# A change to a kernel

A Trainium2 kernel in raw Bass. Each change is traced through the code before it is run; then its result is given, and at the end why.

## The inputs

From the reference program:

~~~python
D_MODEL = 1024
BATCH = 1
SEQ = 256
DEPTH = 1
MLA_HEADS = 8
QK_NOPE_DIM = 64
QK_ROPE_DIM = 32
QK_HEAD_DIM = QK_NOPE_DIM + QK_ROPE_DIM
V_HEAD_DIM = 64
Q_LORA_RANK = 256
KV_LORA_RANK = 128
ROPE_THETA = 10000.0
Q_BLOCK = 128
MLA_OUT = MLA_HEADS * V_HEAD_DIM
MLA_IN = Q_LORA_RANK + KV_LORA_RANK + QK_ROPE_DIM
RWKV_HEADS = 8
RWKV_HEAD_DIM = 64
RWKV_DIM = RWKV_HEADS * RWKV_HEAD_DIM
DECAY_LORA = 64
ICLR_LORA = 64
VRES_LORA = 32
GATE_LORA = 128
RWKV_GN_EPS = 64e-5
RWKV_IN = 3 * RWKV_DIM + DECAY_LORA + ICLR_LORA + GATE_LORA
N_IN = MLA_IN + RWKV_IN
MIX_DIM = MLA_OUT + RWKV_DIM
N_EXPERTS = 32
TOP_K = 4
D_FF_EXPERT = D_MODEL
SWIGLU_LIMIT = 7.0
SWIGLU_ALPHA = 1.702
EXPERT_BLOCK = 128
DEEPNORM_ALPHA = (2 * DEPTH) ** 0.25
DEEPNORM_BETA = (8 * DEPTH) ** -0.25
LN_EPS = 1e-5
RMS_EPS = 1e-6
DEPTH_2 = 2
D_MIX = D_MODEL
HEAD_DIM = 64
FOX_WIDTH = D_MIX // 4
DIL_WIDTH = D_MIX // 4
HGRN_WIDTH = D_MIX // 2
FOX_HEADS = FOX_WIDTH // HEAD_DIM
HGRN_EXPAND = 128
def setup_inputs(seed=0):
    out = dict(first_inputs(seed))
    for name, value in second_inputs(seed + 1).items():
        if name != "x":
            out[name + "_2"] = value
    return out
def setup_inputs(seed=0):
    import zlib
    import numpy as np
    out = dict(_drawn_inputs(seed))
    spreads = {}
    factors = {'q_norm_g': 3.226,
     'kv_norm_g': 3.079,
     'mla_out_g': 2.913,
     'rwkv_w2': 4.918,
     'rwkv_a2': 3.145,
     'rwkv_k_k': 5.948,
     'rwkv_k_a': 5.257,
     'rwkv_gn_g': 4.098,
     'rwkv_gn_b': 4.517,
     'router_b': 3.451,
     'exp_b1': 7.83,
     'exp_b2': 5.177,
     'ffn1_norm_2': 4.718,
     'mix_norm_2': 4.033,
     'hgrn_lower_bounds_2': 32.443,
     'hgrn_out_norm_2': 24.764,
     'ffn2_norm_2': 5.658,
     'final_norm_2': 8.212}
    for name, (base, spread) in spreads.items():
        noise = np.random.default_rng([zlib.crc32(name.encode()), seed]).standard_normal(out[name].shape)
        drawn = base * np.exp(spread * noise) if base else spread * noise
        out[name] = jnp.asarray(drawn.astype(out[name].dtype))
    for name, factor in factors.items():
        out[name] = (out[name] * factor).astype(out[name].dtype)
    return out
~~~

## The kernel

This version passes the check below. Parts that the changes do not touch are left out, as marked.

~~~python
from contextlib import ExitStack
import numpy as np
import concourse.bass as bass
from concourse import mybir
ALU = mybir.AluOpType
ACT = mybir.ActivationFunctionType
F32 = mybir.dt.float32
F32R = mybir.dt.float32r
I32 = mybir.dt.int32
U8 = mybir.dt.uint8
AX_X = mybir.AxisListType.X
P = 128
T = 256
# ... lines 14 to 30 left out
SLOTS = 64
# ... lines 32 to 67 left out
def shape_constants():
    i = np.arange(P)
    f = np.float32
    base, rwkv = {}, {}
    base["ident"] = np.eye(P)
    base["ones"] = np.ones((P, P))
    base["heads64"] = (i[:, None] // 64 == i[None] // 64)
# ... lines 75 to 79 left out
    base["rot_dil"] = r
# ... lines 81 to 83 left out
    base["causal3"] = packed(np.where(k <= q, 0.0, NEG))
# ... lines 85 to 87 left out
    base["dilated3"] = packed(np.where(count > 0, 8.0 * np.log(np.maximum(count, 1)), NEG))
# ... lines 89 to 92 left out
    base["pick_head"] = sel.reshape(P, -1)
    base["before"] = (i[:, None] < i[None])
    base["slot"] = np.tile(np.arange(SLOTS), (P, 1))
# ... lines 96 to 99 left out
    base["freq_mla"] = col
# ... lines 101 to 105 left out
    base["freq_dil"] = col
    base["half_of"] = (i[:, None] // 32 % 2 == i[None] // 64)
    base["expert_of"] = (i[:, None] % 32 == np.arange(E)[None])
# ... lines 109 to 112 left out
    earlier = [(row // (2 * b) == col // (2 * b)) & (row % (2 * b) < b) & (col % (2 * b) >= b) for b in (1, 2, 4, 8, 16, 32)]
# ... lines 114 to 117 left out
    return base, rwkv, np.concatenate(levels, 1).astype(np.float32), np.stack(later + earlier, 1).astype(np.uint8)
# ... lines 119 to 125 left out
BASE_AT, BASE_N = columns(BASE_PARTS)
# ... lines 127 to 135 left out
def row_places(rows, base):
    at, out = base, {}
# ... lines 138 to 140 left out
    assert at - base <= P
    return out, at - base
# ... lines 143 to 147 left out
        self.engine, self.sem, self.own, self.count = engine, sem, own, {}
# ... lines 149 to 164 left out
    def sem(self, name):
        return self.pool[self.names.setdefault(name, len(self.names))]
# ... lines 167 to 173 left out
def build(nc, A, out, stop=None):
    with ExitStack() as ctx:
# ... lines 176 to 187 left out
        base = sb("base", [P, BASE_N])
# ... lines 189 to 195 left out
        psum = ctx.enter_context(nc.psum_tensor("bank", [P, 8, 512], F32))
        bank = [psum[:, i, :] for i in range(8)]
# ... lines 198 to 203 left out
        used = ctx.enter_context(nc.semaphore("ring_units_used"))
        used_down = ctx.enter_context(nc.semaphore("down_units_used"))
        loaded_odd = [ctx.enter_context(nc.semaphore(f"odd_slot_loaded{i}")) for i in range(8)]
        def const(name):
            at, n = BASE_AT[name]
            return base[:, at:at + n]
        ident, ones, heads64 = const("ident"), const("ones"), const("heads64")
        def par(name, c=0, n=1):
            return params[:, AT[name] + c:AT[name] + c + n]
        def slot3(k, c):
            return ring[:, k, :].rearrange("p (c n) -> p c n", c=c)
        def load_unit(sp, kind, n, src, c=None):
            u = UNIT[(kind, n)]
            if released_before(u):
                sp.wait_ge(used, released_before(u))
            slot = SLOT_OF[u]
            sp.dma_start(slot3(slot, c) if c else ring[:, slot, :], src).then_inc(loaded[slot], 16)
        def unit_ready(engine, kind, n):
            u = UNIT[(kind, n)]
# ... lines 223 to 228 stand in the diff
            for n in units:
                unit_ready(pe, f"ada{third}", n)
                for j in range(4):
                    ins = nc.tensor.matmul(b[32 * j:32 * j + 32, :], c_wide[:, n, :], ring[:, unit_slot(f"ada{third}", n), 512 * j:512 * j + 512],
                                           start=(n == 0), stop=(n == ADA_THIRD - 1), skip_group_check=True)
                ins.then_inc(used, 1)
            return ins
        def turned_columns(tiles):
            return tiles.rearrange("p (k j x) -> p j k x", k=4, j=4)[:, :, :, 0]
        def mod_third(third):
            at = 16 * third
            return (mod[:, at:at + 16].rearrange("p (j k) -> p j k", k=4),
                    par("ada_b", at, 16).rearrange("p (j k) -> p j k", k=4))
        def up_rows(e, k):
            return A["exp_w1"][0, e, P * k:P * k + 2 * P, :].rearrange("(p x) n -> p x n", x=2)
        def cols8(w, c0, n=256):
            return w[:, c0:c0 + n].rearrange("(c p) n -> p c n", p=P)
        block1 = ctx.enter_context(ExitStack())
        ps = sb("ps", [P, RWT, T], where=block1)
# ... lines 248 to 281 left out
        with ExitStack() as c1, Stage(nc, pool) as S:
# ... lines 283 to 321 left out
            def _(sp):
                sp.dma_start(rows[:, :, :], A["param_rows"].rearrange("(a p) d -> p a d", p=P)).then_inc(sem("rows_loaded"), 16)
                sp.dma_start(base[:, 0:FIRST], A["const_base"][:, 0:FIRST]).then_inc(sem("base_loaded"), 16)
# ... lines 325 to 328 left out
                for n in range(IN_UNITS):
                    at = 0 if n == 0 else 416 + 256 * (n - 1)
                    load_unit(sp, "in", n, cols8(A["w_in"][0], at), DC)
                    if n == 0:
                        sp.dma_start(base[:, FIRST:BASE_N], A["const_base"][:, FIRST:BASE_N]).then_inc(sem("tables_loaded"), 16)
# ... lines 334 to 456 left out
                        nc.vector.tensor_tensor(tab[own_rows, 0, :], k_rot[partner_rows, :], tab[partner_rows, 3, :], ALU.mult)
                        st.step(nc.vector.tensor_tensor(k_rot[own_rows, :], k_rot[own_rows, :], tab[own_rows, 2, :], ALU.mult))
                        st.tell(nc.vector.tensor_tensor(k_rot[own_rows, :], k_rot[own_rows, :], tab[own_rows, 0, :], ALU.add), "k_rotated")
                    elif n == 12:
                        dve.wait_ge(small, SMALL_MLA)
                        for j in range(2):
                            nc.vector.tensor_copy(w_uq[:, :, :, QK + j:P:2], w_uq[:, :, :, NOPE + 1 - j:QK:2])
            @S.block.tensor
            def _(pe):
                pe.wait_ge(sem("base_loaded"), 16)
                pe.wait_ge(sem("rows_loaded"), 16)
                nc.tensor.transpose(bank[1][:, 0:N_B], rows[0:N_B, 1, :], ident[0:N_B, 0:N_B]).then_inc(sem("params_turned"), 1)
                nc.tensor.transpose(bank[0][:, 0:N_A], rows[0:N_A, 0, :], ident[0:N_A, 0:N_A]).then_inc(sem("params_turned"), 1)
                pe.wait_ge(sem("x_normed"), TT)
                for c in range(DC):
                    if c >= 4:
                        pe.wait_ge(sem("xT_ready"), c - 3)
                    for a in range(TT):
                        ins = nc.tensor.transpose(bank[4 + c % 4][:, P * a:P * a + P], x_in[:, a, P * c:P * c + P], ident)
# ... lines 476 to 485 stand in the diff
                        pe.wait_ge(sem("tile_taken"), n - TILE_BANKS + 1)
                    if n == 6:
                        pe.wait_ge(sem("latent_squares"), 1)
                        for c in range(2):
                            nc.tensor.matmul(bank[6][:, 0:T], ones, squares[:, c, :], start=(c == 0), stop=(c == 1))
                        nc.tensor.matmul(bank[6][:, T:2 * T], ones, squares[:, 2, :], start=True, stop=True).then_inc(sem("latent_sums"), 1)
                    for k, (w, h) in enumerate(parts_of([part[:, n % 3, :, :] for part in w_parts], h_parts)):
                        for c in range(DC):
                            if n == 0 and k != 1:
                                pe.wait_ge(sem("h_low_ready" if k else "h_high_ready"), c + 1)
                            ins = nc.tensor.matmul(bank[n % TILE_BANKS][:, 0:T], w[:, c, :], h[:, c, :], start=(k == 0 and c == 0), stop=(k == 2 and c == DC - 1))
                            if k == 0 and c == 0 and n >= 4 and n % 2 == 0:
                                ins.then_inc(used, 1)
                    ins.then_inc(sem("tile_ready"), 1)
                pe.wait_ge(sem("tile_ready"), N_TILES)
                pe.sem_inc(used, 1)
        if stop == "inproj":
            return
        KEYS = (P, T)
        AT_KEYS = (0, P)
        def attention(n, scale):
            def tensor(pe, S, lhs, rhs, v, queries_ready, before_turns, aside):
# ... lines 508 to 513 left out
                        ins = nc.tensor.matmul(bank[h % 2][:, AT_KEYS[a]:AT_KEYS[a] + KEYS[a]], lhs(h, a), rhs(h, KEYS[a]), start=True, stop=True)
                    ins.then_inc(sem("scores_ready"), 1)
                def turn(h):
                    pe.wait_ge(sem("probs_scaled"), h + 1)
                    if h >= 2:
                        pe.wait_ge(sem("turned_taken"), h - 1)
                    for j in range(3):
                        ins = nc.tensor.transpose(bank[2 + h % 2][:, P * j:P * j + P], S.probs[:, h % 2, P * j:P * j + P], ident)
                    ins.then_inc(sem("probs_turned"), 1)
                def values(h):
                    pe.wait_ge(sem("turned_taken"), h + 1)
                    if h >= 4 and h % 2 == 0:
                        pe.wait_ge(sem("out_taken"), h // 2 - 1)
                    o = bank[4 + h // 2 % 2][64 * (h % 2):64 * (h % 2) + 64, :]
                    nc.tensor.matmul(o[:, 0:T], v(h, 0), S.turned[:, h % 2, 0:T], start=True, stop=False, skip_group_check=True)
                    nc.tensor.matmul(o[:, P:T], v(h, 1), S.turned[:, h % 2, T:T + P], start=False, stop=True,
                                     skip_group_check=True).then_inc(sem("out_ready"), 1)
                scores(0)
                scores(1)
                before_turns()
# ... lines 534 to 544 stand in the diff
                    b = h % 2
                    dve.wait_ge(sem("scores_ready"), h + 1)
                    if h >= 2:
                        dve.wait_ge(sem("probs_ready"), 2 * (h - 1))
                    st.step(nc.vector.tensor_tensor(S.masked[:, b, :], bank[b][:, 0:3 * P], mask, ALU.add), "masked")
                    for a in range(TT):
                        ins = nc.vector.tensor_reduce(S.peak[:, b, a:a + 1], S.masked[:, b, AT_KEYS[a]:AT_KEYS[a] + KEYS[a]], AX_X, ALU.max)
                    st.step(ins)
                    st.tell(nc.vector.tensor_scalar(S.shift[:, b, :], S.peak[:, b, :], -scale, None, ALU.mult), "peak_ready")
                def divide(h):
                    b = h % 2
                    dve.wait_ge(sem("probs_ready"), 2 * h + 2)
                    st.step(nc.vector.reciprocal(S.den[:, b, :], S.den[:, b, :]))
                    for a in range(TT):
                        part = S.probs[:, b, AT_KEYS[a]:AT_KEYS[a] + KEYS[a]]
                        ins = nc.vector.tensor_scalar(part, part, S.den[:, b, a:a + 1], None, ALU.mult)
                    st.tell(ins, "probs_scaled")
                def take(pair):
                    dve.wait_ge(sem("out_ready"), 2 * pair + 2)
# ... lines 564 to 607 left out
        with ExitStack() as c3, Stage(nc, pool) as S:
# ... lines 609 to 692 left out
            def _(dve):
# ... lines 694 to 707 left out
                nc.vector.tensor_copy(spread.rearrange("p (n j) -> p n j", j=64), ident[:, 0:P:16].unsqueeze(2).to_broadcast([P, HEADS, 64]))
# ... lines 709 to 739 left out
        with ExitStack() as c4, Stage(nc, pool) as S:
# ... lines 741 to 757 left out
            def _(pe):
# ... lines 759 to 772 left out
                def turn(n, src):
                    for m in range(HP):
                        ins = nc.tensor.transpose(bank[n % 4][:, P * m:P * m + P], src(m)[:, P * (n % 2):P * (n % 2) + P], ident)
# ... lines 776 to 780 left out
                for k in range(4):
                    ins = nc.tensor.transpose(bank[6][:, P * k:P * k + P], mod_rows[:, P * k:P * k + P], ident)
# ... lines 783 to 862 left out
        with ExitStack() as c5, Stage(nc, pool) as S:
# ... lines 864 to 901 left out
            def _(pe):
# ... lines 903 to 1019 left out
                for hp in range(HP):
                    for a in range(TT):
# ... lines 1022 to 1027 left out
                        for h2 in range(2):
                            for ph in range(2):
                                r = half_rows(ph)
                                ins = nc.tensor.matmul(bank[6 + ph][half_rows(h2), at:at + 64], ident[r, r], ident[r, r], start=False, stop=True)
                ins.then_inc(sem("m_ready"), 1)
                for hp in range(HP):
                    for a in range(TT):
                        at = 64 * (HP * a + hp)
                        for h2 in range(2):
                            for ph in range(2):
                                r = half_rows(ph)
                                nc.tensor.matmul(bank[ph][half_rows(h2), at:at + 64], nat[r, 1, a, head_cols(h2, hp)],
                                                 za[r, system(h2, hp, a), 64:P], start=(hp == 0 and a == 0), stop=False, skip_group_check=True)
                        for h2 in range(2):
                            for ph in range(2):
                                r = half_rows(ph)
                                ins = nc.tensor.matmul(bank[ph][half_rows(h2), at:at + 64], nat[r, 2, a, head_cols(h2, hp)],
                                                       nat[r, 3, a, head_cols(h2, hp)], start=False, stop=False, skip_group_check=True)
# ... lines 1046 to 1050 left out
                for c in range(1, NCH - 1):
                    pe.wait_ge(sem("state_ready"), c)
                    for hp in range(HP):
                        at = T * (c // 2) + 64 * hp
                        ins = nc.tensor.matmul(bank[c % 2][:, at:at + 64], step_m[:, c, hp, :], state[:, c % 2, hp, :],
                                               start=False, stop=True, skip_group_check=True)
# ... lines 1057 to 1067 left out
                for ph in range(2):
                    for hp in range(HP):
                        for a in range(TT):
                            c = 2 * a + ph
                            at = CH * (2 * hp + a)
                            nc.tensor.matmul(bank[6 + ph][:, at:at + CH], states[:, c, hp, :], alpha_rho[:, hp, 1, CH * c:CH * c + CH],
                                             start=(hp == 0 and a == 0), stop=False, skip_group_check=True)
                pe.wait_ge(sem("mod_rows_ready"), 1)
                pe.wait_ge(sem("out_root"), 1)
                for k in range(4):
                    ins = nc.tensor.transpose(bank[3][:, P * k:P * k + P], mod_rows[:, P * k:P * k + P], ident)
                ins.then_inc(sem("mod_turned"), 1)
                pe.wait_ge(sem("u_taken"), 2)
                for hp in range(HP):
                    for a in range(TT):
                        at = CH * (2 * hp + a)
                        for h2 in range(2):
                            for ph in range(2):
                                r = half_rows(ph)
                                nc.tensor.matmul(bank[6 + ph][half_rows(h2), at:at + CH], us[r, a, hp, h2, :], a3[r, system(h2, hp, a), :],
                                                 start=False, stop=False, skip_group_check=True)
                        for h2 in range(2):
                            for ph in range(2):
                                r = half_rows(ph)
                                ins = nc.tensor.matmul(bank[6 + ph][half_rows(h2), at:at + CH], nat[r, 3, a, head_cols(h2, hp)],
                                                       a4[r, system(h2, hp, a), :], start=False, stop=True, skip_group_check=True)
                ins.then_inc(sem("o_ready"), 1)
            @S.block.scalar
            def _(act):
                st = Steps(act, sem, "act_step")
                def clear(k):
                    h2, c = k % 2, 1 + k // 2 % 3
                    rows, other = half_rows(h2), half_rows(1 - h2)
                    nc.scalar.activation((step_m, states)[k // 6][rows, c, :, other], ident[rows, None, 0:64].to_broadcast([64, HP, 64]), ACT.Copy, scale=0.0)
# ... lines 1102 to 1107 left out
                for n in range(LEVELS):
                    for g in range(2):
                        act.wait_ge(sem(f"x_ready{g}"), n + 1)
# ... lines 1111 to 1118 left out
                nc.scalar.activation(states[:, 0, :, :], ident[:, None, :].to_broadcast([P, HP, P]), ACT.Copy, scale=0.0).then_inc(sem("cleared"), 1)
# ... lines 1120 to 1228 left out
        with ExitStack() as c6, Stage(nc, pool) as S:
# ... lines 1230 to 1239 left out
            def _(pe):
                def mix(m):
                    for c in range(4):
                        w = wo_first if c < 2 else slot3(unit_slot("wo", 0), 2)
                        ins = nc.tensor.matmul(bank[m][:, 0:T], w[:, c % 2, P * m:P * m + P], hT[:, c, :],
                                               start=(c == 0), stop=False, skip_group_check=True)
# ... lines 1246 to 1271 left out
            @S.block.vector
            def _(dve):
                st = Steps(dve, sem, "dve_step")
                for j in range(2):
                    dve.wait_ge(sem("means"), j + 1)
                    st.tell(nc.vector.scalar_tensor_tensor(pairs[j], bank[4 + j][:, :], -1.0 / 64, pairs[j], ALU.mult, ALU.add), "centered")
                for j in range(2):
                    dve.wait_ge(sem("squares"), j + 1)
                    st.step(nc.vector.tensor_tensor(pairs[j], pairs[j], flat(gate[:, 2 * j:2 * j + 2, :]), ALU.mult))
                for j in range(2):
                    dve.wait_ge(sem("roots"), j + 1)
                    st.step(nc.vector.reciprocal(square_pairs[j], square_pairs[j]))
                    st.step(nc.vector.tensor_tensor(pairs[j], pairs[j], square_pairs[j], ALU.mult))
                    nc.vector.tensor_tensor(pairs[j], pairs[j], flat(bonus[:, 2 * j:2 * j + 2, :]), ALU.add)
        if stop == "rwkv":
            return
        rwkv.close()
        block1.close()
        def layer_norm(S, x, root, sq, banks, total=None):
            sem = S.sem
# ... lines 1292 to 1299 stand in the diff
                        ins = nc.tensor.matmul(mean, ones, x[:, c, :], start=(c == 0), stop=(c == DC - 1))
                    ins.then_inc(sem("mean_ready"), 1)
                for c in range(DC):
                    if c % 2 == 0:
                        pe.wait_ge(sem("squares"), c // 2 + 1)
                    ins = nc.tensor.matmul(var, ones, sq[:, c, :], start=(c == 0), stop=(c == DC - 1))
                ins.then_inc(sem("var_ready"), 1)
            def scalar(act):
                for j in range(4):
                    act.wait_ge(sem("centered"), j + 1)
                    nc.scalar.activation(sq[:, 2 * j:2 * j + 2, :], x[:, 2 * j:2 * j + 2, :], ACT.Square).then_inc(sem("squares"), 1)
                act.wait_ge(sem("var_ready"), 1)
                nc.scalar.activation(root, var, ACT.Sqrt, bias=1e-5, scale=1.0 / D).then_inc(sem("root_ready"), 1)
            def vector(dve, st):
                dve.wait_ge(sem("mean_ready"), 1)
                for j in range(4):
                    xj = x[:, 2 * j:2 * j + 2, :]
                    st.tell(nc.vector.scalar_tensor_tensor(xj, mean.unsqueeze(1).to_broadcast([P, 2, T]), -1.0 / D, xj, ALU.mult, ALU.add), "centered")
                dve.wait_ge(sem("root_ready"), 1)
                st.step(nc.vector.reciprocal(root, root))
# ... lines 1320 to 1345 left out
        with ExitStack() as c7, Stage(nc, pool) as S:
# ... lines 1347 to 1370 left out
            def _(sp):
                sp.wait_ge(sem("b_loaded"), 128)
                for k in range(0, 8, 2):
                    sp.dma_start(ring_odd[:, k:k + 2, :], up_rows(1, k)).then_inc(loaded_odd[k], 16)
                for n in (2, 3, 0, 1):
                    if 8 + n in WO_SLOTS:
                        sp.wait_ge(used, UNIT[("wo", WO_SLOTS.index(8 + n))] + 1)
                    sp.dma_start(slot3(8 + n, 2), A["exp_w2"][0, 0, T * n:T * n + T, :].rearrange("(p x) n -> p x n", x=2)
                                 ).then_inc(loaded[8 + n], 16)
            @S.block.tensor
            def _(pe):
                for n in (1, 2):
                    unit_ready(pe, "wo", n)
                for m in range(DC):
                    for c in range(4, DC):
                        w = slot3(unit_slot("wo", c // 2 - 1), 2)
                        ins = nc.tensor.matmul(bank[m][:, 0:T], w[:, c % 2, P * m:P * m + P], hT[:, c, :],
                                               start=False, stop=(c == DC - 1), skip_group_check=True)
                    ins.then_inc(sem("mix_ready"), 1)
# ... lines 1390 to 1395 stand in the diff
                    for j in range(4):
                        c = 4 * (n % 2) + j
                        ins = nc.tensor.transpose(bank[n % 2][:, P * j:P * j + P], hT[:, c, P * (n // 2):P * (n // 2) + P], ident)
                    ins.then_inc(sem("h_turned"), 1)
                pe.wait_ge(sem("router_loaded"), 32)
                for c in range(DC):
                    if c < H_ON_ACT:
                        pe.wait_ge(sem("h_ready"), c + 1)
                    else:
                        pe.wait_ge(sem("h_ready_dve"), c - H_ON_ACT + 1)
                    j = c % 4
                    ins = nc.tensor.matmul(bank[4][E * j:E * j + E, 0:T], w_r[:, c, :], hT[:, c, :], start=(c < 4), stop=(c >= 4), skip_group_check=True)
                ins.then_inc(sem("groups_ready"), 1)
                turn_h(0)
                pe.wait_ge(sem("groups_taken"), 1)
                for a in range(TT):
                    ins = nc.tensor.matmul(bank[7][:, E * a:E * a + E], groups[:, P * a:P * a + P], const("expert_of"), start=True, stop=True)
                ins.then_inc(sem("logits_ready"), 1)
                for n in range(1, 4):
                    turn_h(n)
                pe.wait_ge(sem("rank_parts"), 1)
                pe.wait_ge(sem("chosen_ready"), 1)
                nc.tensor.matmul(bank[5][:, 0:E], before_r[:, :], chosen[:, 0, :], start=True, stop=True)
                nc.tensor.matmul(bank[5][:, E:2 * E], before_r[:, :], chosen[:, 1, :], start=True, stop=False)
# ... lines 1420 to 1425 stand in the diff
                    gather_half(n, bank[2 + n]).then_inc(sem("first_xt_ready"), 1)
            @S.block.scalar
            def _(act):
                act.dma_start(w_r[:, :, :], A["router_w"][0].rearrange("(c p) e -> p c e", p=P)).then_inc(sem("router_loaded"), 16)
                act.dma_start(b_r[:, :], A["router_b"].to_broadcast([P, E])).then_inc(sem("router_loaded"), 16)
                for part in range(2):
                    for half in range(2):
                        at = 2 * E * part + E * half
                        act.dma_start(b[at:at + E, 0:F_E], A["exp_b1"][0, :, F_E * half:F_E * half + F_E]).then_inc(sem("b_loaded"), 16)
                        act.dma_start(b[at:at + E, F_E:F_E + D // 2], A["exp_b2"][0, :, D // 2 * half:D // 2 * half + D // 2]).then_inc(sem("b_loaded"), 16)
                for j in range(2):
                    nc.scalar.activation(xT[:, 4 * j:4 * j + 4, :], xT[:, 4 * j:4 * j + 4, :], ACT.Copy, scale=ALPHA).then_inc(sem("x_scaled"), 1)
                nc.scalar.activation(before_r[:, :], const("before"), ACT.Copy)
                nc.scalar.activation(ones_r[:, :], ones, ACT.Copy).then_inc(sem("rank_parts"), 1)
                act.wait_ge(sem("b_loaded"), 128)
                nc.scalar.activation(b_parts[:, :], b[:, :], ACT.Copy).then_inc(sem("b_rounded"), 1)
                ln_act(act)
                act.wait_ge(sem("h_gain_ready"), 1)
                for c in range(H_ON_ACT):
# ... lines 1445 to 1461 left out
            def _(dve):
# ... lines 1463 to 1468 left out
                for m in range(DC):
                    dve.wait_ge(sem("mix_ready"), m + 1)
                    dve.wait_ge(sem("x_scaled"), m // 4 + 1)
                    st.step(nc.vector.scalar_tensor_tensor(xT[:, m, :], bank[m][:, 0:T], mod[:, 16 + m:17 + m], xT[:, m, :],
                                                           ALU.mult, ALU.add), "x_ready")
# ... lines 1474 to 1530 left out
        with ExitStack() as c8:
# ... lines 1532 to 1538 left out
            with nc.Fori(0, n_passes) as p, Stage(nc, pool) as S:
# ... lines 1540 to 1573 left out
                def _(pe):
# ... lines 1575 to 1598 left out
                    def up(e, side, i, xt=xt, halfway=None):
# ... lines 1600 to 1602 left out
                        for b in range(2):
                            nc.tensor.matmul(bank[b][:, :], choose[:, side, :], b_parts[:, 512 * b:512 * b + 512],
                                             start=True, stop=False, skip_group_check=True)
                        if side == 0 and (not isinstance(e, int) or e):
                            pe.wait_ge(sem("xt_taken"), e)
                        for c in range(DC):
# ... lines 1609 to 1611 left out
                            for q, at, b in ((0, 0, 0), (3, 64, 1), (1, 0, 1), (2, 64, 0)):
                                at = at ^ 64 * side
                                ins = nc.tensor.matmul(bank[b][at:at + SLOTS, :], xt[:, c, SLOTS * side:SLOTS * side + SLOTS],
                                                       (ring, ring_odd)[side][:, c, 512 * q:512 * q + 512], start=False, stop=(c == DC - 1), skip_group_check=True)
                            ins.then_inc(used, 1)
                    def turn_units(e):
                        pe.wait_ge(sem("u_ready"), e + 1)
                        for j in range(4):
                            ins = nc.tensor.transpose(bank[6][:, P * j:P * j + P], lin[:, T * (j // 2) + j % 2:T * (j // 2) + T:2], ident)
                        ins.then_inc(sem("u_turned"), 1)
                    def turn_gates(i):
                        pe.wait_ge(sem("gates_picked"), i + 1)
                        for dh in range(2):
                            for a in range(TT):
                                ins = nc.tensor.transpose(bank[7][:, T * dh + P * a:T * dh + P * a + P],
                                                          pick_gate[:, a, dh:dh + 2, :].rearrange("p e s -> p (e s)"), ident)
                        ins.then_inc(sem("gates_turned"), 1)
                    def down(e, side, first=2):
# ... lines 1630 to 1634 left out
                        for dh in range(2):
                            nc.tensor.matmul(bank[first + dh][:, :], choose[:, side, :], b_parts[:, F_E:F_E + D // 2],
                                             start=True, stop=False, skip_group_check=True)
                        for k in range(4):
                            w = slot3(down_slot(e, k), 2)
                            for x in range(2):
                                r = 2 * k + x
                                for dh in range(2):
                                    at, rows = 64 * (dh ^ side), 64 * (r // 4 ^ side)
                                    ins = nc.tensor.matmul(bank[first + dh][at:at + 64, :], ut[:, r % 4, rows:rows + 64],
                                                           w[:, x, 512 * dh:512 * dh + 512], start=False, stop=(r == 7), skip_group_check=True)
                            ins.then_inc(used_down, 1)
                    def back(i, k, b):
# ... lines 1648 to 1650 left out
                        for j in range(2):
                            m = 2 * n + j
                            for part, y in enumerate((y_high, y_low)):
                                ins = nc.tensor.matmul(b[:, T * j:T * j + T], y[:, P * m:P * m + P], chosen_rows[:, n // 2, :],
                                                       start=(part == 0), stop=(part == 1), skip_group_check=True)
                        ins.then_inc(sem("back"), 1)
                    def body(i, first=False, after_next=False):
# ... lines 1658 to 1662 left out
                            back(i - 2, 1, bank[7])
                        if after_next:
                            pe.wait_ge(sem("next_xt_taken"), 2)
                        gather(0)
                        if not first:
                            pe.wait_ge(sem("acc_added"), i * 4 - 6)
                            back(i - 2, 2, bank[7])
                        gather(1)
                        if not first:
                            pe.wait_ge(sem("acc_added"), i * 4 - 7)
                            back(i - 2, 3, bank[6])
                            pe.wait_ge(sem("acc_added"), i * 4 - 5)
                        turn_gates(i - 1)
                        down(i * 2 - 2, 0)
                        if not first:
                            pe.wait_ge(sem("acc_added"), i * 4 - 4)
                        turn_units(i * 2 - 1)
                        up(i * 2, 0, i)
                        down(i * 2 - 1, 1)
# ... lines 1682 to 1687 stand in the diff
                        body(i)
                    gather_next()
                    body(MIDDLE, after_next=True)
                    with pe.Fori(MIDDLE + 1, PAIRS) as i:
                        body(i)
                    def back_before_last():
                        pe.wait_ge(sem("ut_ready"), E - 1)
                        for k, b in enumerate((6, 7, 4, 5)):
                            back(LAST - 1, k, bank[b])
                        pe.wait_ge(sem("acc_added"), 4 * (LAST - 1) + 2)
                        turn_gates(LAST)
                    up(E - 1, 1, LAST, halfway=back_before_last)
                    down(E - 2, 0)
# ... lines 1701 to 1708 stand in the diff
                        for n in range(2):
                            act.wait_ge(sem("xt_ready"), i * 2 + (n - 1))
                            take_half_x(n, bank[4 + n], xt).then_inc(sem("xt_taken"), 1)
                    def gate_units(e):
                        act.wait_ge(sem("glu_ready"), e + 1)
                        nc.scalar.activation(sg[:, :], glu[:, :], ACT.Sigmoid, scale=SW_ALPHA).then_inc(sem("sg_ready"), 1)
                    def take_units(e):
                        act.wait_ge(sem("u_turned"), e + 1)
                        nc.scalar.activation(ut[:, :, :].rearrange("p c s -> p (c s)"), bank[6][:, :], ACT.Copy).then_inc(sem("ut_ready"), 1)
                    def take_y(e, side, i, first=2):
                        act.wait_ge(sem("slot_gates"), i + 1)
                        act.wait_ge(used_down, p * (4 * E) + (e * 4 + 4))
                        for dh in range(2):
                            at = 64 * (dh ^ side)
                            nc.scalar.activation(y_high[at:at + 64, 512 * dh:512 * dh + 512], bank[first + dh][at:at + 64, :], ACT.Copy,
                                                 scale=slot_gate[at:at + 64, dh:dh + 1]).then_inc(sem("y_high"), 1)
                    def body(i):
                        gate_units(i * 2 - 1)
                        take_x(i)
# ... lines 1728 to 1747 left out
                def _(dve):
# ... lines 1749 to 1788 left out
                    def add_back(i, banks):
                        for k, b in enumerate(banks):
# ... lines 1791 to 1983 left out
            def turn_root(dve):
                dve.wait_ge(sem(f + "root"), 1)
                nc.vector.reciprocal(root[:, :], root[:, :]).then_inc(sem(f + "rstd"), 1)
                dve.wait_ge(sem(f + "rstd"), 1)
            def first_unit(pe, u, multiply):
                for c in range(DC):
                    pe.wait_ge(sem(f + "h_high"), c + 1)
                    if c == 0:
                        pe.wait_ge(high2, u + 1)
                    multiply(0, c)
                    if c == 0:
                        pe.wait_ge(low2, u + 1)
                    multiply(1, c)
                    pe.wait_ge(sem(f + "h_low"), c + 1)
                    ins = multiply(2, c)
                return ins
            return parts_high, parts_low, add_squares, add_up, take_root, turn_root, first_unit
        def opening(S, f):
            sem = S.sem
# ... lines 2003 to 2016 stand in the diff
                    nc.scalar.activation(squares[:, 2 * j:2 * j + 2, :], xT[:, 2 * j:2 * j + 2, :], ACT.Square).then_inc(sem("squares"), 1)
                split_high(act, 0)
                act.wait_ge(sem("var_ready"), 1)
                nc.scalar.activation(root[:, :], var, ACT.Sqrt, bias=1e-5, scale=1.0 / D).then_inc(sem("root_ready"), 1)
                for c in range(DC):
                    act.wait_ge(sem("scaled"), c // 2 + 1)
                    nc.scalar.activation(h_parts[0][:, c, :], xT[:, c, :], ACT.Identity, bias=open_gain[:, 1, c:c + 1],
                                         scale=open_gain[:, 0, c:c + 1]).then_inc(sem(f + "h_high"), 1)
                    if c % 2:
                        nc.scalar.activation(xT[:, c, :], xT[:, c, :], ACT.Identity, bias=par("ln2_b", c), scale=par("ln2_g", c)
                                             ).then_inc(sem("x_odd"), 1)
                split_high(act, 1)
                for j in range(4):
                    act.wait_ge(sem("x_even"), j + 1)
                    act.wait_ge(sem("x_odd"), j + 1)
                    nc.scalar.activation(squares[:, 2 * j:2 * j + 2, :], xT[:, 2 * j:2 * j + 2, :], ACT.Square).then_inc(sem(f + "squares"), 1)
            def vector(dve):
                st = Steps(dve, sem, "dve_step")
                st.tell(nc.vector.memset(fox_bias[:, :], 0.0), "bias_cleared")
# ... lines 2036 to 2063 left out
        def closing(S, f, flip):
# ... lines 2065 to 2071 left out
            def tensor(pe):
# ... lines 2073 to 2084 left out
                for a in range(TT):
                    for c in range(2):
                        nc.tensor.matmul(sums_at[:, a:a + 1], squares[:, c, P * a:P * a + P], ones[:, 0:1], start=(a == 0 and c == 0), stop=False,
                                         skip_group_check=True)
                pe.wait_ge(sem(f + "last_squares"), 4)
                for a in range(TT):
                    for c in (6, 7):
                        ins = nc.tensor.matmul(sums_at[:, a:a + 1], squares[:, c, P * a:P * a + P], ones[:, 0:1], start=False, stop=(c == 7),
                                               skip_group_check=True)
# ... lines 2094 to 2096 left out
            def gains(act):
                for c in range(DC):
                    ins = nc.scalar.activation(turned_gain[:, c, :], ident, ACT.Copy, scale=par("final_norm_2", c))
# ... lines 2100 to 2140 left out
        def ffn(S, f, L, base_unit, norm_name, flip, update, first_split, tables=None, opens=None, closes=None,
# ... lines 2142 to 2179 left out
            def _(pe):
                def high_weights(b, w_parts, at, moving, start):
                    return nc.tensor.matmul(b[:, :], w_parts[0][:, at:at + P], moving.rearrange("p a t -> p (a t)"), start=start, stop=False,
                                            skip_group_check=True)
                def low_weights(b, w_parts, at, moving, stop):
                    return nc.tensor.matmul(b[:, 0:T], w_parts[1][:, at:at + P], moving[:, 0, :], start=False, stop=stop, skip_group_check=True)
                def multiply(n):
# ... lines 2187 to 2189 left out
                    if mat == "down" and g == G - 1:
# ... lines 2191 to 2193 left out
                        for m in range(DC):
                            if m % 2 == 0:
                                pe.wait_ge(sem(f + "low_added"), m // 2 + 1)
                            for k, (w, part) in enumerate(((0, 0), (1, 0), (0, 1))):
                                for x in range(2):
                                    at = D * x + P * m
                                    ins = nc.tensor.matmul(sums(m)[:, 0:T], w_parts[w][:, at:at + P], units[:, 2 * g + x, part, :],
                                                           start=False, stop=(k == 2 and x == 1), skip_group_check=True)
# ... lines 2202 to 2222 left out
                    elif n == 0:
                        passes = parts_of(w_parts, h_parts)
                        def one(k, c):
                            w, h = passes[k]
                            for x in range(2):
                                at = T * c + P * x
                                half = T * (k == 2)
                                ins = nc.tensor.matmul(bank_of(mat, g, x)[:, half:half + T], w[:, at:at + P], h[:, c, :],
                                                       start=(k == 0 and c == 0), stop=(k == 2 and c == DC - 1), skip_group_check=True)
# ... lines 2232 to 2365 left out
        def mixing(S, f, L, base_unit, flip, update):
# ... lines 2367 to 2398 left out
            def _(pe):
                def multiply(n):
# ... lines 2401 to 2404 left out
                    def one(k, c):
                        w, h = passes[k]
                        for x in range(2):
                            flags = dict(start=(k == 0 and x == 0 and c == 0), stop=(k == 2 and c == DC - 1), skip_group_check=True)
# ... lines 2409 to 2436 left out
                def scores(p):
# ... lines 2438 to 2447 left out
                    for a in range(TT):
                        for x in range(2):
                            rows = slice(64 * x, 64 * x + 64)
                            b = bk[x][:, AT_KEYS[a]:AT_KEYS[a] + KEYS[a]]
                            ins = nc.tensor.matmul(b, qk[rows, t0, P * a:P * a + P], qk[rows, t0 + 2, 0:KEYS[a]], start=True, stop=(p >= 2),
                                                   skip_group_check=True)
                        if p < 2:
                            for x in range(2):
                                rows = slice(64 * x, 64 * x + 64)
                                b = bk[x][:, AT_KEYS[a]:AT_KEYS[a] + KEYS[a]]
                                ins = nc.tensor.matmul(b, pick_fox[rows, 2 * p + x, :], fox_parts[rows, 0:KEYS[a]], start=False, stop=True,
                                                       skip_group_check=True)
                    ins.then_inc(sem(f + "scores"), 1)
                def turn(p):
                    for x in range(2):
# ... lines 2463 to 2465 left out
                        for j in range(3):
                            ins = nc.tensor.transpose(TURN_BANK[x][:, P * j:P * j + P], probs[:, x, P * j:P * j + P], ident)
                        ins.then_inc(sem(f + "probs_turned"), 1)
                def values(p):
# ... lines 2470 to 2477 left out
                    for x in range(2):
                        nc.tensor.matmul(bk[5][64 * x:64 * x + 64, 0:T], v(x, 0), turned[:, x, 0:T], start=True, stop=False, skip_group_check=True)
                    for x in range(2):
                        ins = nc.tensor.matmul(bk[5][64 * x:64 * x + 64, P:T], v(x, 1), turned[:, x, T:T + P], start=False, stop=True,
                                               skip_group_check=True)
                    ins.then_inc(sem(f + "values"), 1)
                def level(n):
# ... lines 2485 to 2492 left out
                    for h in range(4):
                        for a in range(TT):
                            at = 64 * (2 * h + a)
                            if n == NEAR:
                                ins = nc.tensor.matmul(b[0:64, at:at + 64], kr[:, h, P * a:P * a + 64], qp[:, h, P * a + 64:P * a + P],
                                                       start=True, stop=True, skip_group_check=True)
                                continue
                            for s in range(2):
                                t = slice(P * a + 64 * s, P * a + 64 * s + 64)
                                ins = nc.tensor.matmul(b[64 * s:64 * s + 64, at:at + 64], kr[:, h, t], qp[:, h, t], start=True, stop=True,
                                                       skip_group_check=True)
# ... lines 2504 to 2510 left out
                def hgrn_values():
# ... lines 2512 to 2516 left out
                    for h in range(4):
                        b = bk[7 - h // 2][:, T * (h % 2):T * (h % 2) + T]
                        nc.tensor.matmul(b, hv[:, 0, P * h:P * h + P], at_[:, h, 0:2, :].rearrange("p a t -> p (a t)"),
                                         start=True, stop=False, skip_group_check=True)
                        ins = nc.tensor.matmul(b[:, P:T], hv[:, 1, P * h:P * h + P], at_[:, h, 2, :], start=False, stop=True, skip_group_check=True)
# ... lines 2522 to 2526 left out
                def out_part(n, tiles):
# ... lines 2528 to 2533 left out
                    for c, k in order:
# ... lines 2535 to 2541 left out
                        for x in range(2):
                            at = T * c + P * x
                            ins = nc.tensor.matmul(bk[OUT_BANK[n]][:, T * x:T * x + T], w[:, at:at + P], mix_part(h, c),
                                                   start=(k == 0 and x == 0 and c == 0), stop=(k == 2 and c == tiles[-1] and not ins_left[n] - len(tiles)),
                                                   skip_group_check=True)
# ... lines 2547 to 2550 left out
                for n in range(MIX_UNITS):
# ... lines 2552 to 2556 left out
                    if n == 2:
                        pe.wait_ge(sem(f + "rstd"), 1)
                        for a in range(TT):
                            ins = nc.tensor.transpose(bk[4][:, T + P * a:T + P * a + P], root[:, P * a:P * a + P], ident)
# ... lines 2561 to 2914 left out
        def end_layer(S, f, L, update, span, closes=None):
            return ffn(S, f, L, L * LAYER_UNITS + U_FFN2, "ffn2_norm_2", 4 * L ^ 4, update, False, closes=closes, span=span)
        update = None
# ... lines 2918 to 2973 left out
~~~

## The check

Each version is built for the chip and then run in the instruction-level simulator with its race detector on. The run must end, and the outputs must be finite and agree with the reference within bounds. A version can fail by a data race, a semaphore race, a deadlock, NaN or inf, wrong values, a read of memory that it has not written, or a refusal by the build. The simulator fills memory that was never written with NaN and refuses most reads of bytes that still belong to an earlier tile. The race detector takes semaphore waits and drains, with what follows from them, as order. Queue order serves between TensorE's matmuls and transposes, except in the row-tile case below; on another engine it does not order a compute instruction's write after an earlier compute instruction's read, whatever the distance. It also counts as data races, when nothing orders them, two engines on one PSUM bank and 32-partition quadrant, reads included; two matmuls from different row tiles of one tiling mode into one bank and quadrant; and two Pool instructions in which different Q7 cores both read or both write the same 16 partitions, the cores being counted from each operand's start partition. A wait on an engine's compute instruction covers its earlier compute instructions. Most reads of SBUF or PSUM bytes last written under another tensor's name are refused, padding included.

## Change 1, to the kernel above

~~~diff
--- before.py
+++ after.py
@@ -223,6 +223,9 @@
             engine.wait_ge(loaded[SLOT_OF[u]], 16 * (loads_into(SLOT_OF[u], u) + 1))
         def unit_slot(kind, n):
             return SLOT_OF[UNIT[(kind, n)]]
+        def keep_busy(b, n):
+            for _ in range(n):
+                nc.tensor.matmul(b[:, T:T + P], ident, base[:, 0:P], start=True, stop=True, skip_group_check=True)
         def load_ada(sp, third, n):
             load_unit(sp, f"ada{third}", n, A["ada_w"][0][P * n:P * n + P, SLOT * third:SLOT * third + SLOT])
         def sum_ada(pe, third, b, units=range(ADA_THIRD)):
@@ -476,10 +479,12 @@
                     ins.then_inc(sem("x_turned"), 1)
                 pe.wait_ge(sem("c_wide_ready"), 1)
                 sum_ada(pe, 0, bank[2])
+                keep_busy(bank[1], 3)
                 pe.wait_ge(sem("mod_rows_ready"), 1)
                 for k in range(4):
                     ins = nc.tensor.transpose(bank[3][:, P * k:P * k + P], mod_rows[:, P * k:P * k + P], ident)
                 ins.then_inc(sem("mod_turned"), 1)
+                keep_busy(bank[1], 4)
                 for n in range(N_TILES):
                     pe.wait_ge(sem("low_ready"), n + 1)
                     if n >= TILE_BANKS:
@@ -534,11 +539,15 @@
                 for h in range(n):
                     if h + 2 < n:
                         scores(h + 2)
+                    if h >= n - 2:
+                        keep_busy(bank[0], 2 + 5 * (h == n - 1))
                     if h:
                         values(h - 1)
                     turn(h)
                     aside(h)
+                keep_busy(bank[0], 2)
                 values(n - 1)
+                keep_busy(bank[0], 3)
             def vector(dve, st, S, mask, dst, after_softening, before_last):
                 sem = S.sem
                 def soften(h):
@@ -1292,8 +1301,10 @@
             mean, var = bank[banks[0]][:, 0:T], bank[banks[1]][:, 0:T]
             def tensor(pe):
                 if total is not None:
+                    keep_busy(bank[banks[0]], 5)
                     pe.wait_ge(sem("x_added"), 1)
                     nc.tensor.matmul(mean, ones, total, start=True, stop=True).then_inc(sem("mean_ready"), 1)
+                    keep_busy(bank[banks[0]], 5)
                 else:
                     for c in range(DC):
                         pe.wait_ge(sem("x_ready"), c + 1)
@@ -1390,6 +1401,7 @@
                 pe.wait_ge(sem("mix_ready"), DC)
                 pe.sem_inc(used, 2)
                 ln_pe(pe)
+                keep_busy(bank[6], 14)
                 def turn_h(n):
                     if n >= 2:
                         pe.wait_ge(sem("h_turned_taken"), n - 1)
@@ -1420,6 +1432,7 @@
                 nc.tensor.matmul(bank[5][:, E:2 * E], ones_r[:, :], chosen[:, 0, :], start=False, stop=True)
                 nc.tensor.matmul(bank[5][:, 2 * E:3 * E], ones_r[:, :], chosen[:, 0, :], start=True, stop=False)
                 nc.tensor.matmul(bank[5][:, 2 * E:3 * E], ones_r[:, :], chosen[:, 1, :], start=False, stop=True).then_inc(sem("ranks_ready"), 1)
+                keep_busy(bank[6], 5)
                 pe.wait_ge(sem("h_turned_taken"), 4)
                 pe.wait_ge(sem("first_picked"), 1)
                 for n in range(2):
@@ -1682,6 +1695,7 @@
                         pe.wait_ge(sem("ut_ready"), i * 2)
                         turn_units(i * 2)
                     up(0, 0, 0, first_xt)
+                    keep_busy(bank[4], 11)
                     turn_units(0)
                     body(1, first=True)
                     with pe.Fori(2, MIDDLE) as i:
@@ -1701,8 +1715,10 @@
                     pe.wait_ge(sem("acc_added"), 4 * (LAST - 1) + 1)
                     turn_units(E - 1)
                     down(E - 1, 1, first=4)
+                    keep_busy(bank[0], 6)
                     for k, b in enumerate((6, 7, 2, 3)):
                         back(LAST, k, bank[b])
+                    keep_busy(bank[0], 8)
                 @S.block.scalar
                 def _(act):
                     def take_x(i):
@@ -2003,14 +2019,17 @@
             mean, var = bank[6][:, 0:T], bank[7][:, 0:T]
             halves = qp[:, :, :]
             def tensor(pe):
+                keep_busy(bank[6], 8)
                 pe.wait_ge(sem("halves_added"), 2)
                 for c in range(2):
                     ins = nc.tensor.matmul(mean, ones, halves[:, c, :], start=(c == 0), stop=(c == 1))
                 ins.then_inc(sem("mean_ready"), 1)
+                keep_busy(bank[6], 12)
                 for c in range(4):
                     pe.wait_ge(sem("pairs_added"), c // 2 + 1)
                     ins = nc.tensor.matmul(var, ones, squares[:, 4 * (c // 2) + c % 2, :], start=(c == 0), stop=(c == 3))
                 ins.then_inc(sem("var_ready"), 1)
+                keep_busy(bank[6], 14)
             def scalar(act):
                 for j in range(4):
                     act.wait_ge(sem("centered"), j + 1)
~~~

### Trace

**Step 1. Hunks in order.**
- Helper `keep_busy(b, n)`: n matmuls into `b[:, T:T + P]` (columns 256 to 383, 128 partitions), `start=True`, operands `ident` and `base[:, 0:P]`, no semaphore.
- Input projection: 3 into bank 1 after `sum_ada`, 4 into bank 1 after `mod_turned`.
- Attention: bank 0, at h = n-2 and n-1, before `values(n - 1)` and after it.
- `layer_norm.tensor`, `total` branch: 5 into `bank[banks[0]]` before the `x_added` wait, 5 after `mean_ready`.
- c7: 14 into bank 6 after `ln_pe`, 5 into bank 6 after `ranks_ready`.
- Expert loop: 11 into bank 4 after `up(0, 0, 0, first_xt)`; 6 and 8 into bank 0 at the end.
- `opening.tensor`: bank 6, 8 before `halves_added`, 12 after `mean_ready`, 14 after `var_ready`.

**Step 2. Is the helper's matmul legal, and are its operands written?** Output is 128 fp32 columns in one bank, moving operand is [128, 128], and both operands lie in SBUF. PE already waits `sem("base_loaded"), 16` and then uses `ident` in transposes. The load under that semaphore is `base[:, 0:FIRST]`. The value of `FIRST` is in left-out lines, and `ones` follows `ident` in the table. No refusal appears. `start=True` clears the has_written bits of the whole bank on the quadrants the matmul writes, here all four, as the Trainium skill's PSUM page states. An open accumulation group in the same bank would therefore be damaged, and this has to be checked place by place.

**Step 3. Input projection, bank 1.** Its earlier use is `nc.tensor.transpose(bank[1][:, 0:N_B], ...)`, taken out by another engine in lines not printed. PE has since waited `x_normed`, `xT_ready` and `c_wide_ready`. Whether one of these covers that evacuation rests on left-out lines. Forward: tile n = 1 opens with `start=(k == 0 and c == 0)` into `bank[n % TILE_BANKS][:, 0:T]`, on the same queue, so nothing pending is lost. No fault is shown here.

**Step 4. Attention, bank 0, taking n = 8.** Scores for h = 6 fill `bank[0]` columns 0 to 383 and are issued in trip h = 4. In trip 6 the new call writes columns 256 to 383, the second query block's last keys. Has `soften(6)` read them by then? PE's `turn(5)` in trip 5 waited `probs_scaled` at 6, which `divide(5)` gives. If `soften(6)` precedes `divide(5)` on VectorE, the `masked` read is covered. The order of those calls is in left-out lines. The `soften` guard `2 * (h - 1)` = 10 for h = 6 fits that order but does not prove it. In trip 7, `turn(6)` waited `probs_scaled` at 7, and `divide(6)` needs the probabilities of head 6, so that call is closed. `values` writes banks 4 and 5, so no open group is hit by the clear.

**Step 5. `layer_norm`, `total` branch, after `mean_ready`.** The lines are:
`nc.tensor.matmul(mean, ones, total, start=True, stop=True).then_inc(sem("mean_ready"), 1)`
`keep_busy(bank[banks[0]], 5)`
with `mean = bank[banks[0]][:, 0:T]`. VectorE does `dve.wait_ge(sem("mean_ready"), 1)` and then four `scalar_tensor_tensor` operations reading `mean.unsqueeze(1)`. Do the five matmuls share a bank with those reads? Yes: columns 256 to 383 against columns 0 to 255 of one 512-column bank, over all four quadrants. Does anything hold PE until the reads end? Its next wait is `squares`, which comes after all five. `mean_ready` orders only the first matmul before the reads. The columns differ, but the PSUM page states that a collision goes by bank and quadrant, not by address. Both sides are printed; only whether a caller passes `total` is not.

**Step 6. Same branch, before `x_added`.** In c7, after its mix matmuls, PE waits only its own `sem("mix_ready"), DC` before `ln_pe`. VectorE reads `bank[m][:, 0:T]` for every m from 0 to 7 under `mix_ready`, and PE has received nothing back from it. If the c7 call passes `total`, the first five writes to `bank[banks[0]]` are also unordered with that bank's read. The call is in left-out lines.

**Step 7. c7, bank 6.** After `ln_pe`, PE has waited `squares` up to 4. Each of those follows `centered`, and every chunk of `xT` has by then come out of the mix banks, so VectorE's read of bank 6 at m = 6 is done. If `banks[1]` were 6, ScalarE's `Sqrt` read of `var` would collide, but the value of `banks` is not printed. The later five after `ranks_ready` meet no printed reader of bank 6 in this stage.

**Step 8. Expert loop.** Bank 4 after the first `up`: in the first pass the first inputs came through `first_xt`, gathered in banks 2 and 3, and `take_half_x` reads bank 4 only after a later gather. The 6 into bank 0 after `down(E - 1, 1, first=4)` follow `turn_units(E - 1)`, which waits `u_ready` for the last expert, and those units derive from banks 0 and 1. `back(LAST, ...)` uses banks 6, 7, 2, 3. Bank 0 has no printed reader then.

**Step 9. `opening`.** `mean, var = bank[6][:, 0:T], bank[7][:, 0:T]`. The mean matmuls give `mean_ready`, and at once `keep_busy(bank[6], 12)` issues twelve writes to bank 6, ahead of the `pairs_added` wait. The reader of `mean` must come between: ScalarE squares `xT` after `centered`, and centring needs the mean. The exact reading instruction is in left-out lines, but `mean` exists only in bank 6, and a reader released by `mean_ready` is not ordered with the twelve. The 14 after `var_ready` are different: `var` is in bank 7, and PE has waited `pairs_added`, which comes after squares and so after centring. Those are harmless.

This gives step 5's pattern a second time, with no dependence on `total`.

**Step 10. Weighing.** The added writes touch no live columns in these places, so values would hold. The likely first failure is PE writing the mean's bank while another engine, released by `mean_ready`, reads it: first in `layer_norm` if `total` is passed, otherwise in `opening`. No semaphore orders them on any schedule. Steps 3, 4 and 7 leave only possible faults of the same kind. The forecast is a data race by PSUM bank conflict.

Verdict before the run: it fails with a data race (chance of passing: 6 in 100).

### Result

The version failed with a data race.

~~~text
PsumBankConflict: PSUM bank conflict (core 0): PE WRITE(bank) and the earlier DVE READ(bank) both use PSUM bank 2, partitions 0-31, and nothing orders them: the earlier instruction is DVE instruction #289 and engine PE is only synchronized with DVE instructions through #280.
Prior Instruction I-3275 : DVE TensorScalarPtr wait:S[stage19]>=1 out=[dt.float32@xT_set+512:[[2048, 128], [1, 256]]] in=[dt.float32@bank_set+1024:[[4096, 128], [1, 256]], dt.float32@mod_set+18:[[48, 128], [1, 1]], dt.float32@xT_set+512:[[2048, 128], [1, 256]]] op0=AluOpType.mult reverse0=False op1=AluOpType.add reverse1=False apply_transpose=False is_tensor_scalar_addr=False is_scalar_tensor_tensor=True is_tensor_tensor_scan=False negate_second_output=False  update:S[stage29]++1
Current Instruction I-3088 :  PE Matmult out=[dt.float32@bank_set+1280:[[4096, 128], [1, 128]]] in=[dt.float32@base_set:[[2146, 128], [1, 128]], dt.float32@base_set:[[2146, 128], [1, 128]]] start_tensor_calc=True stop_tensor_calc=True tile_size=(128, 128) tile_position=(0, 0) 
~~~

## Trying a fix

Step 6 found it: I-3275 is the m = 2 read (`mod_set+18`) of bank 2; I-3088, at offset 1280, column 256, is the fill ahead of `x_added`. PE covers DVE only through #280, not #289. That fill needs the wait first; steps 5 and 9 need another bank.

~~~diff
--- before.py
+++ after.py
@@ -1302,8 +1302,8 @@
             def tensor(pe):
                 if total is not None:
+                    pe.wait_ge(sem("x_added"), 1)
                     keep_busy(bank[banks[0]], 5)
-                    pe.wait_ge(sem("x_added"), 1)
                     nc.tensor.matmul(mean, ones, total, start=True, stop=True).then_inc(sem("mean_ready"), 1)
-                    keep_busy(bank[banks[0]], 5)
+                    keep_busy(bank[banks[1]], 5)
                 else:
                     for c in range(DC):
@@ -2025,5 +2025,5 @@
                     ins = nc.tensor.matmul(mean, ones, halves[:, c, :], start=(c == 0), stop=(c == 1))
                 ins.then_inc(sem("mean_ready"), 1)
-                keep_busy(bank[6], 12)
+                keep_busy(bank[7], 12)
                 for c in range(4):
                     pe.wait_ge(sem("pairs_added"), c // 2 + 1)
~~~

`x_added` likely follows all eight mix reads, so both banks of the norm are free after it. The fills after `mean_ready` then use the variance bank, whose result PE writes only later, in both norms. No semaphore count changes. Left-out lines hold the risk: `banks[1]` might be 6, meeting the fourteen fills in c7, and an unseen reader may use bank 7 in `opening` or bank 4 in the expert loop. A pass is more likely than not. Chance of passing: 77 in 100.

The patched version passed the check.

The run confirms that the two patched places and the fills left in place pass the check together; the patched version was not run on a chip. The patch cures the fault without a new wait. It gives up one overlap: the first five fills no longer run during the `x_added` wait. That `x_added` follows all eight reads, and that `banks[1]` is free, were guesses at left-out lines. No hunk was tested alone.

## Why change 1 failed

The deciding rule, from the Trainium skill's PSUM page and the check: two engines whose accesses nothing orders conflict by bank and 32-partition quadrant, disjoint columns included.

Before the change, TensorE's first write to the mean's bank in this branch stood after the `x_added` wait, and its next matmuls, after the `squares` wait, went to the variance bank. The change put five writes to the mean's bank ahead of the `x_added` wait, where nothing orders them after VectorE's m = 2 read.

A run on the chip would be harmed when the two overlap in time: the page reports `PSUM_COLLISION` and mostly wrong data for the reader.

The trace in hindsight. Right kind, but the pair ranked first was not the one reported. Step 6 named the real pair, on condition that c7 passes `total`; step 10 then put "another engine, released by `mean_ready`, reads it" first. The reported reader waits for `mix_ready` and `x_scaled`, not for `mean_ready`. That ranking is the trace's deciding error: if c7 passes `total`, the calls of step 6 come earlier in TensorE's program than those of step 5, and step 10 leaves step 6 out of its weighing.

The result settles that c7 passes `total` with `banks[0]` = 2. The pairs of steps 5 and 9 were not run to a report. The patched version has neither, since those calls moved to `bank[banks[1]]` and `bank[7]`. Steps 3, 4 and 7 rested on left-out lines; their calls stand in the patched version, which passed the simulator.

To carry over. When filler matmuls are added, list every read and write by another engine in the target PSUM bank and the quadrants written, whatever its columns. Each must be ordered before the fills, by a wait that TensorE has already made, or after them, by a signal that covers the fills. A semaphore counting TensorE's own matmuls shows nothing about the evacuation.
